# A change to a kernel

A Trainium2 kernel in raw Bass. Each change is traced through the code before it is run; then its result is given, and at the end why.

## The inputs

From the reference program:

~~~python
D_MODEL = 2048
BATCH = 1
SEQ = 256
DEPTH = 1
D_RNN = 2048
N_RNN_BLOCKS = 8
RNN_BLOCK = D_RNN // N_RNN_BLOCKS
CONV_WIDTH = 4
LRU_C = 8.0
N_Q_HEADS = 32
N_KV_HEADS = 4
HEAD_DIM = 64
Q_GROUP = N_Q_HEADS // N_KV_HEADS
WINDOW = 128
ATTN_BLOCK = 128
ROPE_THETA = 10000.0
D_FF = 4 * D_MODEL
RMS_EPS = 1e-6
NEG_INF = -1e30
IN_SPLITS = (D_RNN, D_RNN, N_Q_HEADS * HEAD_DIM, N_KV_HEADS * HEAD_DIM, N_KV_HEADS * HEAD_DIM, D_MODEL, D_MODEL)
IN_OFFSETS = tuple(int(o) for o in np.cumsum(IN_SPLITS)[:-1])
D_IN = int(sum(IN_SPLITS))
ATT_HEADS = 8
ATT_QK_DIM = 64
ATT_V_DIM = 2 * ATT_QK_DIM
D_ATT = ATT_HEADS * ATT_V_DIM
D_ATT_QK = ATT_HEADS * 2 * ATT_QK_DIM
Q_BLOCK = 128
D_SSM = D_MODEL // 2
SSM_GROUP = 16
SSM_GROUPS = D_SSM // SSM_GROUP
SSM_STATE = 64
DT_MIN = 1e-3
DT_MAX = 1e-1
IN_SIZES = (D_ATT_QK, D_ATT_QK, D_ATT, D_ATT, D_SSM, D_SSM, D_MODEL, D_MODEL)
N_IN = sum(IN_SIZES)
_drawn_inputs = setup_inputs
def setup_inputs(seed=0):
    out = dict(first_inputs(seed))
    for name, value in second_inputs(seed + 1).items():
        if name != "x":
            out[name + "_2"] = value
    return out
def setup_inputs(seed=0):
    import zlib
    import numpy as np
    out = dict(_drawn_inputs(seed))
    spreads = {}
    factors = {'b_rg_a': 8.0,
     'b_rg_x': 8.0,
     'attn_sinks': 3.726,
     'ln_gain_2': 8.0,
     'q_norm_gain_2': 8.0,
     'k_norm_gain_2': 8.0,
     'lambda_q1_2': 8.0,
     'lambda_k1_2': 8.0,
     'lambda_q2_2': 64.0,
     'lambda_k2_2': 64.0,
     'subln_gain_2': 64.0,
     'ssm_lambda_re_2': 64.0,
     'ssm_lambda_im_2': 64.0,
     'ssm_log_dt_2': 64.0,
     'ssm_b_re_2': 64.0,
     'ssm_b_im_2': 64.0,
     'ssm_c_re_2': 64.0,
     'ssm_c_im_2': 64.0,
     'ssm_d_2': 7.525,
     'w_glu_2': 3.001,
     'b_glu_2': 64.0}
    for name, (base, spread) in spreads.items():
        noise = np.random.default_rng([zlib.crc32(name.encode()), seed]).standard_normal(out[name].shape)
        drawn = base * np.exp(spread * noise) if base else spread * noise
        out[name] = __import__('jax').numpy.asarray(drawn.astype(out[name].dtype))
    for name, factor in factors.items():
        out[name] = (out[name] * factor).astype(out[name].dtype)
    return out
~~~

## The kernel

This version passes the check below. Parts that the changes do not touch are left out, as marked.

~~~python
from contextlib import ExitStack, contextmanager
import numpy as np
import concourse.bass as bass
from concourse import mybir
P = 128
F32 = mybir.dt.float32
F32R = mybir.dt.float32r
I32 = mybir.dt.int32
ALU = mybir.AluOpType
ACT = mybir.ActivationFunctionType
AX = mybir.AxisListType
ds = bass.ds
SEQ, D, DFF = 256, 2048, 8192
TT = SEQ // P
KT = D // P
NC = 512
QPC = NC // P
RING = 4
LEAD = RING - 1
NH = D // NC
# ... lines 21 to 30 left out
class Chain:
    def __init__(self, eng, sem):
        self.eng, self.sem, self.base, self.n, self.at, self.per = eng, sem, 0, 0, None, 0
# ... lines 34 to 37 left out
    def wait(self):
        value = self.base + self.n
        self.eng.wait_ge(self.sem, value if self.at is None else self.at * self.per + value)
    def link(self, ins):
        self.mark(ins)
        self.wait()
# ... lines 44 to 47 left out
        self.at, self.per, self.n = i, per, 0
# ... lines 49 to 51 left out
        self.at, self.n = None, 0
FIRST_ROWS = [("norm_mix_pre", 16), ("conv_w", 64), ("conv_b", 16), ("b_rg_a", 16), ("b_rg_x", 16)]
SECOND_ROWS = [("lru_lambda", 16), ("norm_mlp_pre", 16), ("ln_gain_2", 16), ("ssm_d_2", 8), ("b_glu_2", 8),
               ("ssm_lambda_re_2", 32), ("ssm_lambda_im_2", 32)]
def columns(rows):
    at, out = 0, {}
    for name, n in rows:
        out[name] = at
        at += n
# ... lines 61 to 66 stand in the diff
            return ctx.enter_context(nc.sbuf_tensor(name, shape, dt))
        def two_views(name, shape):
            with nc.sbuf_tensor(name + "_f", shape, F32) as plain:
                pass
            return plain, sb(name + "_r", shape, F32R)
        def ps(name, shape):
            return ctx.enter_context(nc.psum_tensor(name, shape, F32))
        def sem(name):
            return ctx.enter_context(nc.semaphore(name))
# ... lines 76 to 78 left out
        h_hi = sb("h_hi", [P, KT, SEQ], F32R)
        h_lo = sb("h_lo", [P, KT, SEQ], F32R)
# ... lines 81 to 87 left out
        stg = sb("stg", [P, TT, NC])
        tmp = sb("tmp", [P, TT, NC])
        tmp2 = sb("tmp2", [P, TT, NC])
        pt1 = sb("pt1", [P, P])
        pt2 = sb("pt2", [P, P])
        ident = sb("ident", [P, P])
        cosb = sb("cosb", [P, TT, 32])
        sinb = sb("sinb", [P, TT, 32])
        small = sb("small", [P, 64])
        keep = sb("keep", [P, 2, SEQ])
# ... lines 98 to 100 left out
        sinks = sb("sinks", [P, 32])
# ... lines 102 to 105 left out
        freq = sb("freq", [P, 32])
# ... lines 107 to 109 left out
        s5p = sb("s5p", [P, 12, 32])
# ... lines 111 to 119 left out
        gains2 = sb("gains2", [P, 2])
        sub_gain = sb("sub_gain", [P, P])
        acc = [ps(f"acc{n}", [P, 2 * NC]) for n in range(2)]
# ... lines 123 to 129 left out
        tps_free = sem("tps_free")
        side_landed = sem("side_landed")
# ... lines 132 to 137 stand in the diff
        ang_ready, sin_ready, lam_exp = sem("ang_ready"), sem("sin_ready"), sem("lam_exp")
        e_lam_ready, lam_ready = sem("e_lam_ready"), sem("lam_ready")
        a_chain, v_chain, g_chain = sem("a_chain"), sem("v_chain"), sem("g_chain")
# ... lines 141 to 168 left out
        o2_ready, o2_sq, o_ms, o_rstd = sem("o2_ready"), sem("o2_sq"), sem("o_ms"), sem("o_rstd")
        z2_ready, gated = sem("z2_ready"), sem("gated")
# ... lines 171 to 176 stand in the diff
        o_xr, o_yr, o_q = 0, D, 2 * D
        o_k = 3 * D
# ... lines 179 to 183 left out
        S = KT // 2
        K8 = 8
        PAIR = S + K8 // 2
        U_KV, U_QX = 0, 1
        U_YR = U_QX + 2 * NH
# ... lines 189 to 204 left out
        T_MIX = T_QX + NH
        T_MLP_IN = T_MIX + NH
        T_MLP = T_MLP_IN + NH
        T_N2 = T_MLP + 4 * NH
        T_A = T_N2 + NH
        T_B = T_A
        H_X, H_MIX, H_MLP_IN, H_MLP = 0, NH, 2 * NH, 3 * NH
# ... lines 212 to 231 left out
        lam_rows = slab_h[:, 0:1, :].rearrange("p k c -> p (k c)").rearrange("p (n d) -> p n d", n=4)
# ... lines 233 to 264 left out
        xc4 = stg[:, :, :].rearrange("p t (k c) -> p (t k) c", c=SEQ)
        xr_c = i4
        yr_c = [k_t[:, :, :], xc4]
        rec4 = tmp[:, :, :].rearrange("p t (k c) -> p (t k) c", c=SEQ)
        a4 = tmp2[:, :, :].rearrange("p t (k c) -> p (t k) c", c=SEQ)
# ... lines 270 to 275 stand in the diff
            x_view = slab_i[:, :, :].rearrange("p (t k) c -> p t (k c)", t=TT)
            def load(weights, col, k0, g, s):
                if not isinstance(g, int) or g >= RING:
                    sp.wait_ge(lo_ready, g - LEAD)
                src = weights[k0 * P:(k0 + 2) * P, col]
                sp.dma_start(raw[:, s % RING, :, :], src.rearrange("(t p) n -> p t n", p=P)).then_inc(raw_landed[s % RING], 16)
            def unit(weights, col, g0, k_tiles=KT, k0=0):
                for s in range(k_tiles // 2):
                    load(weights, col, k0 + 2 * s, g0 + s, s)
            def past(i, stride, const):
                return i * stride + (const - stride)
            for c in range(NH):
                at = slice(c * NC, (c + 1) * NC)
                sp.dma_start(x_view[:, :, at], x_in[:, :, at]).then_inc(x_landed[c], 16)
                if c < LEAD:
# ... lines 291 to 296 stand in the diff
            with sp.Fori(1, 3) as i:
                for j in range(2):
                    unit(w_in, ds(past(i, 2 * NC, o_yr + j * NC), NC), past(i, 2 * S, (U_YR + j) * S))
            with sp.Fori(1, NH + 1) as i:
                for j, (w, o) in enumerate(((w_in, o_gr), (a["w_rnn_proj"][0], 0), (w_in, o_ga), (a["w_attn_proj"][0], 0))):
                    unit(w, ds(past(i, NC, o), NC), past(i, 4 * S, (U_MIX + j) * S))
            with sp.Fori(1, 3) as i:
                for j in range(2):
                    unit(a["w_out"][0], ds(past(i, 2 * NC, j * NC), NC), past(i, 2 * S, (U_OUT + j) * S))
            with sp.Fori(1, NH + 1) as f:
                for j in range(4):
                    unit(w_up, ds(past(f, D, j * NC), NC), past(f, 8 * S, (U_MLP + j) * S))
                for j in range(4):
                    for s in range(S):
                        sp.wait_ge(lo_ready, past(f, 8 * S, (U_MLP + 4 + j) * S + s - LEAD))
# ... lines 312 to 323 left out
            for o, w, g in ((o_gssm, w_pssm, G_A), (o_gatt, w_patt, G_B)):
                with sp.Fori(1, NH + 1) as i:
                    unit(w_in2, ds(past(i, NC, o), NC), past(i, PAIR, g))
                    unit(w, ds(past(i, NC, 0), NC), past(i, PAIR, g + S), K8)
            for c in range(NH):
                unit(w_out2, slice(c * NC, (c + 1) * NC), G_O + c * S)
            out_view = out[0].rearrange("(t p) d -> p t d", p=P)
            for c in range(NH):
                at = slice(c * NC, (c + 1) * NC)
                sp.wait_ge(x_final, c + 1)
                sp.dma_start(out_view[:, :, at], x_view[:, :, at]).then_inc(out_landed, 16)
            sp.wait_ge(out_landed, 16 * NH)
        @block.gpsimd
        def _(pool):
            chain = Chain(pool, g_chain)
# ... lines 339 to 358 stand in the diff
            chain.link(pool.affine_select(out=mask[:, P:3 * P], in_=mask[:, P:3 * P], compare_op=ALU.is_ge, fill=NEG,
                                          base=P, pattern=[[-1, 2 * P]], channel_multiplier=1))
            pool.affine_select(out=mask[:, P:3 * P], in_=mask[:, P:3 * P], compare_op=ALU.is_ge, fill=NEG,
                               base=WINDOW - P - 1, pattern=[[1, 2 * P]], channel_multiplier=-1).then_inc(mask_ready, 1)
# ... lines 363 to 368 stand in the diff
                chain.link(pool.tensor_tensor(t_low[:, :], t_row, phi[:, 1, 0:1].broadcast_to([P, SEQ]), ALU.mult))
                chain.link(pool.tensor_tensor(turn_f, turn_f, k_round, ALU.subtract))
# ... lines 371 to 377 left out
            for n in range(5):
# ... lines 379 to 384 stand in the diff
                                pool.dma_start(rgw[c % 2][g][:, 2 * b:2 * b + 2, :],
                                               a[name][0][2 * c + b].rearrange("(k p) c -> p k c", p=P))\
                                    .then_inc(rgw_landed[c % 2], 16)
                    def normalise(i, c, p):
                        pool.wait_ge(total_ready, lin(i, 4, 4 * c + p + 1))
                        for t, at in ((0, slice(0, P)), (1, slice(P, 3 * P))):
                            r_ = att[:, 2 * p:2 * p + 2, 10 + t:11 + t].broadcast_to([P, 2, at.stop - at.start])
# ... lines 392 to 395 left out
                    def conv(c, k):
                        late = 3 - k
                        if k == 3:
# ... lines 399 to 403 left out
                            chain.wait()
# ... lines 405 to 434 left out
                    pool.dma_start(slab_f[:, 0:8, :].rearrange("p k c -> p (k c)"),
                                   a["norm_mix_post"].broadcast_to([P, D])).then_inc(post_landed, 16)
                    pool.dma_start(slab_f[:, 8:16, :].rearrange("p k c -> p (k c)"),
                                   a["norm_mlp_post"].broadcast_to([P, D])).then_inc(post_landed, 16)
# ... lines 439 to 443 left out
                    pool.tensor_copy(keep[:, 0, :], keep[:, 1, :].bitcast(I32)).then_inc(t_ready, 1)
# ... lines 445 to 512 left out
        def _(act):
# ... lines 514 to 516 left out
            def split_hi(i, stride, const, j):
                act.wait_ge(raw_landed[j % RING], lin(i, stride // RING * 16, 16 * ((const + j) // RING + 1)))
                if i is not None or const + j >= RING:
                    act.wait_ge(pe_used, lin(i, stride, const + j - LEAD))
                nc.scalar.activation(w_hi[:, j % RING], raw[:, j % RING], ACT.Copy).then_inc(hi_ready, 1)
            def steps(i, stride, const, hooks=None, subgroups=S, start=0):
                for j in range(start, subgroups):
                    split_hi(i, stride, const, j + LEAD)
                    for f in (hooks or {}).get(j, []):
                        f()
            def unit_over(i, stride, const):
                act.wait_ge(pe_used, lin(i, stride, const + S))
            def evac_hi(dest, t_index, scale=1.0):
                act.wait_ge(tps_ready, t_index)
                settle()
                if isinstance(scale, float):
                    nc.scalar.activation(dest, feat(tps), ACT.Copy, scale=scale).then_inc(tps_hi, 1)
                    return
                for b in range(QPC):
# ... lines 536 to 558 stand in the diff
                        act.wait_ge(x_half, {0: 0, T_MLP_IN: NH, T_N2: 2 * NH}[t0] + c + 1)
                    for b in (2 * half, 2 * half + 1):
                        at = c * QPC + b
                        ins = nc.scalar.activation(h_hi[:, at, :], x_bank(c, b), ACT.Copy, scale=col[:, at:at + 1])
                    ins.then_inc((x_half_hi, tps_hi)[half], 1)
            def x_squares(c, first_x):
                if first_x is None:
                    act.wait_ge(x_landed[c], 16)
                else:
                    act.wait_ge(x_new, first_x + c + 1)
# ... lines 569 to 573 left out
            def rotary_sines():
# ... lines 575 to 577 left out
            def exponentials():
                act.wait_ge(lam_exp, 1)
                nc.scalar.activation(lam4[:, 2:4], lam4[:, 0:2], ACT.Exp)
                nc.scalar.activation(s5p[:, 2, :], s5p[:, 9, :], ACT.Exp).then_inc(lam_exp, 1)
                nc.scalar.activation(lru[:, 1, :], lru[:, 0, :], ACT.Exp, scale=-1.0).then_inc(e_lam_ready, 1)
            def row_copy(index):
# ... lines 584 to 599 stand in the diff
            steps(None, 0, U_KV * S, hooks, start=2)
            unit_over(None, 0, U_KV * S)
            act.wait_ge(rstd_ready, 1)
            for t in range(TT):
                ins = nc.scalar.activation(v_tok[:, t, :], tok(acc[0])[:, t, SEQ:2 * SEQ], ACT.Copy, scale=rstd[:, t:t + 1])
            ins.then_inc(v_ready, 1)
            def attention(i, c):
                def q_copy():
                    act.wait_ge(tps_ready, lin(i, 1, c + T_QX + 1))
                    settle()
                    nc.scalar.activation(k_c[:, :].unsqueeze(1), k_t[:, span(i, 1, c), :], ACT.Copy)
                    nc.scalar.activation(v_c, v_tok[:, :, span(i, 64, 64 * c, 64)], ACT.Copy)
                    nc.scalar.activation(q_c, feat(tps), ACT.Copy).then_inc(tps_free, 1)
# ... lines 613 to 624 left out
                def pt_copy(p):
                    act.wait_ge(pt_done, lin(i, 4, 4 * c + p + 1))
                    nc.scalar.activation(prob_t[p % 2], turned_p, ACT.Copy).then_inc(pt_copied, 1)
                def y_hi(p):
                    act.wait_ge(pv_done, lin(i, 4, 4 * c + p + 1))
                    settle()
                    nc.scalar.activation(slab_fr[:, span(i, QPC, QPC * c + p), :].rearrange("p o (t c) -> p (o t) c", t=TT),
                                         y_banks, ACT.Copy).then_inc(att_hi, 1)
                places = [(2, q_copy)]
                for p, at in enumerate(SOFT_AT):
                    places += [(at + 1, lambda p=p: exps(p)), (Y_ATT_AT[p] - 1, lambda p=p: pt_copy(p)), (Y_ATT_AT[p], lambda p=p: y_hi(p))]
                return placed(places, S, 2)[0]
# ... lines 637 to 643 stand in the diff
                steps(i, 2 * S, (U_QX + 2) * S, beside_q)
            beside_xr, beside_yr = attention(None, NH - 1)
            steps(None, 0, (U_QX + 2 * NH - 1) * S, beside_xr)
            def y_high(c):
                act.wait_ge(y_ready, 2 * c + 2)
                nc.scalar.activation(slab_er[:, c * QPC:(c + 1) * QPC, :], a4, ACT.Copy).then_inc(y_hi_ready, 1)
# ... lines 650 to 662 left out
            def decays(c):
                chain.wait()
# ... lines 665 to 706 left out
            def s5_trig_():
# ... lines 708 to 710 left out
                nc.scalar.activation(s5p[:, 6, :], s5p[:, 4, :], ACT.Sin).then_inc(s5_trig, 1)
# ... lines 712 to 735 left out
            def mlp_units(f, b):
                def whole_turns(j):
# ... lines 738 to 742 left out
                    nc.scalar.activation(k_round, k_round, ACT.Copy, bias=-ROUND).then_inc(k_ready, 1)
                def halves(j):
# ... lines 745 to 749 left out
                    nc.scalar.activation(table[:, 0, :], sq5, ACT.Copy, scale=-2.0, bias=1.0).then_inc(half_ready, 1)
# ... lines 751 to 801 left out
            def b_copy(c):
                act.wait_ge(b_turned, c + 1)
                nc.scalar.activation(b_t, tps[:, 0:2 * P].rearrange("p (n c) -> p n c", n=2), ACT.Copy).then_inc(b_copied, 1)
# ... lines 805 to 809 left out
            def gelu5(c):
                act.wait_ge(y5_read, c + 1)
                chain.link(nc.scalar.activation(u_feat[:, c, :], y5, ACT.Gelu_apprx_tanh))
                nc.scalar.activation(slab_fr[:, c, :], u_feat[:, c, :], ACT.Copy).then_inc(yg_ready, 1)
# ... lines 814 to 842 left out
            for c in range(2):
# ... lines 844 to 852 left out
                nc.scalar.activation(slab_fr[:, 8 + c * QPC:8 + (c + 1) * QPC, :], rec4, ACT.Copy).then_inc(glu_hi, 1)
# ... lines 854 to 868 left out
            def w_copy(n):
                act.wait_ge(w2_turned, n + 1)
                nc.scalar.activation(w_t, tps[:, 0:3 * P], ACT.Copy).then_inc(w2_copied, 1)
# ... lines 872 to 883 left out
            def y2_high(i):
                act.wait_ge(y2_turned, i + 1)
                nc.scalar.activation(slab_fr[:, 2 * i:2 * i + 2, :], feat(tps)[:, 0:2, :], ACT.Copy).then_inc(y2_hi, 1)
# ... lines 887 to 923 left out
        def _(dve):
            chain = Chain(dve, v_chain)
            V = nc.vector
            def split_lo(i, stride, const, j):
                dve.wait_ge(hi_ready, lin(i, stride, const + j + 1))
                V.tensor_tensor(w_lo[:, j % RING], raw[:, j % RING], w_hi[:, j % RING].bitcast(F32), ALU.subtract)\
                    .then_inc(lo_ready, 1)
            def steps(i, stride, const, hooks=None, subgroups=S, start=0):
                for j in range(start, subgroups):
                    split_lo(i, stride, const, j + LEAD)
                    for f in (hooks or {}).get(j, []):
                        f()
            def unit_over(i, stride, const):
                dve.wait_ge(pe_used, lin(i, stride, const + S))
            def evac_lo(hi, lo, hi_index, scale=1.0):
                dve.wait_ge(tps_hi, hi_index)
                if isinstance(scale, float):
                    V.scalar_tensor_tensor(lo, feat(tps), scale, hi.bitcast(F32), ALU.mult, ALU.subtract)\
                        .then_inc(tps_free, 1)
# ... lines 943 to 946 left out
                ins.then_inc(tps_free, 1)
            def mean_square(columns, sq_index):
                dve.wait_ge(sq_ready, sq_index)
                if columns > 1:
                    chain.link(V.tensor_reduce(small[:, 8:10], ssq[:, :, 0:columns], AX.X, ALU.add))
                    src = small[:, 8:10]
                else:
                    src = ssq[:, :, 0]
                V.tensor_scalar(small[:, 4:6], src, 1.0 / D, EPS, ALU.mult, ALU.add).then_inc(ms_ready, 1)
            def reduce_angle(x, k, r):
                chain.link(V.tensor_scalar(k, x, 1.0 / TWO_PI, ROUND, ALU.mult, ALU.add))
                chain.link(V.tensor_scalar(k, k, ROUND, None, ALU.subtract))
                chain.link(V.scalar_tensor_tensor(r, k, -PI_A, x, ALU.mult, ALU.add))
# ... lines 960 to 967 stand in the diff
                        dve.wait_ge(x_half_hi, {H_X: 0, H_MLP_IN: NH, H_N2: 2 * NH}[hi_index] + c + 1)
                    for b in (2 * half, 2 * half + 1):
# ... lines 970 to 978 stand in the diff
                dve.wait_ge(side_landed, 64)
                chain.mark(V.tensor_copy(small[:, 2:4], small[:, 0:2].bitcast(I32)))
                chain.link(V.tensor_copy(keep[:, 1, :], keep[:, 0, :].bitcast(I32)))
                chain.mark(V.tensor_scalar(keep[:, 1, :], keep[:, 1, :], 0.0, 1.0, ALU.is_equal, ALU.mult))
                for t in range(TT):
                    chain.mark(V.tensor_scalar(pi2[:, 2, t * 32:(t + 1) * 32], freq[:, :], small[:, 2 + t:3 + t], None, ALU.mult))
                chain.wait()
# ... lines 986 to 992 stand in the diff
                                           ALU.mult, ALU.add))
                chain.mark(V.tensor_scalar(neg_sinks, sinks[:, :], -1.0, None, ALU.mult))
                dve.wait_ge(rstd_ready, 1)
                chain.mark(V.tensor_scalar(half_rstd, rstd, 0.5, None, ALU.mult))
# ... lines 997 to 1002 stand in the diff
                log_dt = s5p[:, 10:12, :].rearrange("p a t -> p (a t)").rearrange("p (t h) -> p t h", h=2)
                for h in range(2):
                    chain.mark(V.tensor_copy(s5p[64 * h:64 * h + 64, 9, :], log_dt[64 * h:64 * h + 64, :, h]))
                for n in range(2):
                    chain.mark(V.tensor_tensor(lam_rows[:, 2 * n, :], lam_rows[:, 2 * n, :], lam_rows[:, 2 * n + 1, :], ALU.mult))
                groups = ident[:, :].rearrange("p (a g c) -> p a g c", g=2, c=16)
                for g in range(2):
                    chain.mark(V.tensor_reduce(parity[:, g:g + 1], groups[:, :, g, :], AX.XY, ALU.add))
                chain.wait()
                for n in range(2):
                    ins = V.tensor_reduce(lam4[:, n:n + 1], lam_rows[:, 2 * n, :], AX.X, ALU.add)
                ins.then_inc(lam_exp, 1)
            def softplus():
# ... lines 1016 to 1033 left out
            def rotate(bank, heads, t, dest, twice):
                x = bank[:, t, 0:heads * 64].rearrange("p (h u f) -> p h u f", u=2, f=32)
                cos = cosb[:, t:t + 1, :].unsqueeze(1).broadcast_to([P, heads, 2, 32])
                sin = sinb[:, t:t + 1, :].unsqueeze(1).broadcast_to([P, heads, 2, 32])
# ... lines 1038 to 1041 left out
                for d in dest:
                    chain.mark(V.tensor_tensor(d[:, :, 0, :], xc[:, :, 0, :], xs[:, :, 1, :], ALU.subtract))
                    ins = V.tensor_tensor(d[:, :, 1, :], xc[:, :, 1, :], xs[:, :, 0, :], ALU.add)
                    if d is not dest[-1] or not twice:
                        chain.mark(ins)
# ... lines 1047 to 1064 stand in the diff
            ins.then_inc(stg_ready, 1)
            dve.wait_ge(stg_ready, T_K + 1)
            dve.sem_inc(acc_free[0], 1)
            def rotate_q(i, c):
                unit_over(i, 2 * S, (U_QX + 2 * c) * S)
                if i is None:
                    dve.wait_ge(tps_ready, T_K + 1)
                for t in range(TT):
                    ins = rotate(tok(acc[1]), 8, t, [stg[:, t, :].rearrange("p (h u f) -> p h u f", u=2, f=32)],
# ... lines 1074 to 1077 left out
            def attention(i, c):
# ... lines 1079 to 1099 left out
                for p, at in enumerate(SOFT_AT):
                    places += [(at, lambda p=p: soft(p)), (at + 2, lambda p=p: totals(p)), (Y_ATT_AT[p], lambda p=p: y_lo(p))]
                return placed(places, S, 2)[0]
            def xr_out(i, c):
                unit_over(i, 2 * S, (U_QX + 1 + 2 * c) * S)
                rows_ = row[:, :].unsqueeze(1).broadcast_to([P, QPC, SEQ])
# ... lines 1106 to 1112 stand in the diff
                    beside_xr, beside_q = attention(i, 0)
                    steps(i, 2 * S, (U_QX + 1) * S, beside_xr)
                    beside_q[0] = [lambda: xr_out(i, 0)] + beside_q.get(0, [])
                    steps(i, 2 * S, (U_QX + 2) * S, beside_q)
                    rotate_q(i, 1)
            beside_xr, beside_yr = attention(None, NH - 1)
            steps(None, 0, (U_QX + 2 * NH - 1) * S, beside_xr)
            beside_yr[0] = [lambda: xr_out(None, NH - 1)] + beside_yr.get(0, [])
            no_reset = keep[:, 0:1, :].broadcast_to([P, QPC, SEQ])
            reset = keep[:, 1:2, :].broadcast_to([P, QPC, SEQ])
            def decay(c):
                chain.wait()
# ... lines 1125 to 1128 left out
            def states(c):
                dve.wait_ge(root_ready, c + 1)
                dve.wait_ge(xc_read, c + 1)
                chain.wait()
# ... lines 1133 to 1147 left out
            for c in range(NH):
                u = U_YR + c
                steps(None, 0, u * S, beside_recurrence(c - 1) if c else beside_yr)
                if c == 0:
                    dve.wait_ge(tps_free, T_QX + NH)
                unit_over(None, 0, u * S)
                rows_ = row[:, :].unsqueeze(1).broadcast_to([P, QPC, SEQ])
                V.tensor_tensor(yr_c[c % 2], feat(acc[u % 2]), rows_, ALU.mult).then_inc(acc_free[u % 2], 1)
            def mix_unit(i, c, n, hooks=None):
# ... lines 1157 to 1163 left out
                if n == 3:
                    dve.wait_ge(acc_free[u % 2], lin(i, 2, u // 2 + 1))
                    dve.wait_ge(tps_ready, lin(i, 1, T_MIX + c))
                    V.tensor_tensor(stg[:, :, :], tmp[:, :, :], tmp2[:, :, :], ALU.add).then_inc(stg_ready, 1)
            def mix_low(i, c):
                at = span(i, QPC, QPC * c, QPC)
                dve.wait_ge(tps_hi, lin(i, 1, H_MIX + c + 1))
                V.scalar_tensor_tensor(slab_gr[:, at, :], feat(tps), 0.5, slab_dr[:, at, :].bitcast(F32),
                                       ALU.mult, ALU.subtract).then_inc(tps_free, 1)
# ... lines 1173 to 1211 left out
            def b_bar():
# ... lines 1213 to 1224 left out
                chain.wait()
# ... lines 1226 to 1268 left out
            def mlp_units(f, b):
                for n in range(8):
# ... lines 1271 to 1286 left out
                    if n < 4:
                        dve.wait_ge(acc_free[u % 2], lin(f, 4, u // 2 + 1))
                        dve.wait_ge(tps_ready, lin(f, 4, T_MLP + 4 * b + n))
                        V.tensor_tensor(stg[:, :, :], tmp[:, :, :], tmp[:, :, :], ALU.mult).then_inc(stg_ready, 1)
                    elif b == 0:
                        unit_over(f, 8 * S, u * S)
                        V.tensor_copy(e_tok[:, :, at], tok(acc[u % 2])).then_inc(acc_free[u % 2], 1)
# ... lines 1294 to 1319 left out
            rows = row[:, :].unsqueeze(1).broadcast_to([P, QPC, SEQ])
# ... lines 1321 to 1324 left out
            def z_out(c):
# ... lines 1326 to 1328 left out
                V.tensor_tensor(z_lin, feat(acc[(U_ZS + c) % 2]), rows, ALU.mult).then_inc(acc_free[(U_ZS + c) % 2], 1)
# ... lines 1330 to 1332 left out
            def rotate_in(n):
# ... lines 1334 to 1338 left out
                V.tensor_tensor(t2, bu, tables[n % 4][:, 1:2, :].broadcast_to([P, 2, SEQ]), ALU.mult).then_inc(rot_ready, 1)
# ... lines 1340 to 1399 left out
            def soft2(n):
# ... lines 1401 to 1412 left out
                chain.wait()
# ... lines 1414 to 1416 left out
                chain.wait()
# ... lines 1418 to 1440 left out
            def gate(n):
                h, of = n % 2, att2_of[n % 2]
                dve.wait_ge(o_rstd, n + 1)
                chain.wait()
# ... lines 1445 to 1471 left out
            def merge(i, c):
# ... lines 1473 to 1478 left out
                V.tensor_tensor(stg[:, :, :], tmp[:, :, :], e_tok[:, :, span(i, NC, NC * c, NC)], ALU.add).then_inc(stg_ready, 1)
            def merged_low(i, c):
                at = span(i, QPC, QPC * c, QPC)
                dve.wait_ge(tps_hi, lin(i, 1, H_B + c + 1))
                V.scalar_tensor_tensor(slab_gr[:, at, :], feat(tps), 0.5, slab_dr[:, at, :].bitcast(F32),
                                       ALU.mult, ALU.subtract).then_inc(tps_free, 1)
# ... lines 1485 to 1490 left out
            for c in range(NH):
# ... lines 1492 to 1495 left out
                V.tensor_tensor(x_tok[:, :, at], x_tok[:, :, at], tok(acc[(U_O + c) % 2]), ALU.add).then_inc(x_final, 1)
# ... lines 1497 to 1500 left out
        def _(pe):
            T = nc.tensor
            def unit(i, g_stride, g0, u_stride, u, hi, lo, by_feature=False, hooks=None, before=None, k_tiles=KT):
                par = u % 2
                hooks, before = hooks or {}, before or {}
                if i is not None or u >= 2:
                    pe.wait_ge(acc_free[par], lin(i, u_stride // 2, u // 2))
                for s in range(k_tiles // 2):
                    for f in before.get(s, []):
                        f()
                    pe.wait_ge(lo_ready, lin(i, g_stride, g0 + s + 1))
                    for e in range(2):
                        k = 2 * s + e
                        first, last = k == 0, k == k_tiles - 1
                        wh, wl = w_hi[:, s % RING, e, :], w_lo[:, s % RING, e, :]
                        if by_feature:
                            for m in range(QPC):
                                o = acc[par][:, m * SEQ:(m + 1) * SEQ]
                                c = slice(m * P, (m + 1) * P)
                                T.matmul(o, wh[:, c], hi[:, k, :], start=first and m % 2 == 0, stop=False,
                                         skip_group_check=True)
                                T.matmul(o, wh[:, c], lo[:, k, :], start=False, stop=False, skip_group_check=True)
                                ins = T.matmul(o, wl[:, c], hi[:, k, :], start=False, stop=last, skip_group_check=True)
                        else:
                            for t in range(TT):
                                o = acc[par][:, t * NC:(t + 1) * NC]
                                c = slice(t * P, (t + 1) * P)
                                T.matmul(o, hi[:, k, c], wh, start=first, stop=False)
                                T.matmul(o, hi[:, k, c], wl, start=False, stop=False)
                                ins = T.matmul(o, lo[:, k, c], wh, start=False, stop=last)
                        if e == 1:
                            ins.then_inc(pe_used, 1)
                        for f in hooks.get(k, []):
                            f()
            def turn(i, stride, t_index, blocks=QPC):
                pe.wait_ge(stg_ready, lin(i, stride, t_index + 1))
                if i is not None or t_index:
                    pe.wait_ge(tps_free, lin(i, stride, t_index))
                for t in range(TT):
                    for b in range(blocks):
                        ins = T.transpose(tps[:, b * SEQ + t * P:b * SEQ + (t + 1) * P], stg[:, t, b * P:(b + 1) * P],
                                          ident[:, :])
                ins.then_inc(tps_ready, 1)
            def turn_x(c, t0, first_x):
                if first_x is None:
                    pe.wait_ge(x_landed[c], 16)
                else:
                    pe.wait_ge(x_new, first_x + c + 1)
                if t0 or c >= 2:
                    pe.wait_ge(tps_free, t0 + max(c - 1, 0))
                for half, done in enumerate((x_half, tps_ready)):
                    for t in range(TT):
                        for b in (2 * half, 2 * half + 1):
                            ins = T.transpose(x_bank(c, b)[:, t * P:(t + 1) * P],
                                              x_tok[:, t, c * NC + b * P:c * NC + (b + 1) * P], ident[:, :])
# ... lines 1556 to 1567 stand in the diff
                for t in range(TT):
# ... lines 1569 to 1580 stand in the diff
                        pe.wait_ge(tps_free, lin(i, 1, c + T_QX + 1))
                    else:
                        pe.wait_ge(sc_read, lin(i, 4, 4 * c + p))
                    for t in range(TT):
                        for n in range(2):
                            at = slice(64 * n, 64 * n + 64)
                            ins = T.matmul(side[n][:, t * P:t * P + (t + 1) * P], q_c[at, p, t * P:(t + 1) * P],
# ... lines 1588 to 1611 left out
            pe.wait_ge(tps_free, T_K + 1)
# ... lines 1613 to 1649 left out
            for c in range(NH):
                unit(None, 0, (U_OUT + c) * S, 0, U_OUT + c, slab_dr, slab_gr,
                     hooks={5: [lambda: turn(None, 0, T_MIX + NH - 1)]} if c == 0 else None,
                     before={6: [lambda: pe.wait_ge(tps_free, T_MIX + NH)]} if c == 0 else None)
            for c in range(2):
                turn_x(c, T_MLP_IN, 0)
            def mlp_units(f, b):
                for n in range(8):
                    hooks = {5: [lambda c=n - 1: turn(f, 4, T_MLP + 4 * b + c)]} if 1 <= n <= 4 else None
                    before = {6: [lambda: pe.wait_ge(tps_free, lin(f, 4, T_MLP + 4 * b + 4))]} if n == 4 else None
# ... lines 1660 to 1750 left out
            def by_v2(n):
# ... lines 1752 to 1757 left out
                T.matmul(tps[:, 5 * P:6 * P], w_t[:, 2 * P:3 * P], v[1], start=False, stop=True).then_inc(o2_ready, 1)
# ... lines 1759 to 1780 left out
            pe.wait_ge(tps_free, T_B)
# ... lines 1782 to 1787 left out
            for c in range(NH):
                unit(None, 0, G_O + c * S, 0, U_O + c, slab_dr, slab_gr,
                     hooks={5: [lambda: turn(None, 0, T_B + NH - 1)]} if c == 0 else None,
                     before={6: [lambda: pe.wait_ge(tps_free, T_B + NH)]} if c == 0 else None)
_OUTS = [((1, SEQ, D), "float32")]
def kernel(**inputs):
# ... lines 1794 to 1803 left out
    freq = (_np.float32(10000.0) ** (-_np.arange(0, 64, 2, dtype=_np.float32) / _np.float32(64))).astype(_np.float32)
# ... lines 1805 to 1811 left out
~~~

## The check

Each version is built for the chip and then run in the instruction-level simulator with its race detector on. The run must end, and the outputs must be finite and agree with the reference within bounds. A version can fail by a data race, a semaphore race, a deadlock, NaN or inf, wrong values, a read of memory that it has not written, or a refusal by the build. The simulator fills memory that was never written with NaN and refuses most reads of bytes that still belong to an earlier tile.

## Change 1, to the kernel above

~~~diff
--- before.py
+++ after.py
@@ -61,6 +61,7 @@
     assert at <= P
     return out
 COL1, COL2 = columns(FIRST_ROWS), columns(SECOND_ROWS)
+OTHER_ROWS = FIRST_ROWS[1:]
 def griffin_block_then_ssm_block(nc, a, inv_freq, out):
     with ExitStack() as ctx:
         def sb(name, shape, dt=F32):
@@ -132,6 +133,7 @@
         post_landed, lam_landed, b_landed = sem("post_landed"), sem("lam_landed"), sem("b_landed")
         out_landed = sem("out_landed")
         x_landed = [sem(f"x_landed{c}") for c in range(NH)]
+        gain_landed = sem("gain_landed")
         rows_landed = [sem(f"rows_landed{n}") for n in range(2)]
         ident_ready, pt_ready, cols_ready = sem("ident_ready"), sem("pt_ready"), sem("cols_ready")
         mask_ready, mask2_ready, v_ready = sem("mask_ready"), sem("mask2_ready"), sem("v_ready")
@@ -171,6 +173,7 @@
         y2_turned, y2_hi, y2_out = sem("y2_turned"), sem("y2_hi"), sem("y2_out")
         x_final = sem("x_final")
         x_half, x_half_hi, e_final = sem("x_half"), sem("x_half_hi"), sem("e_final")
+        x_half_lo = sem("x_half_lo")
         w_in, w_up, w_down = a["w_in"][0], a["w_mlp_up"][0], a["w_mlp_down"][0]
         w_in2, w_glu = a["w_in_2"][0], a["w_glu_2"][0]
         w_patt, w_pssm, w_out2 = a["w_proj_att_2"][0], a["w_proj_ssm_2"][0], a["w_out_2"][0]
@@ -270,6 +273,18 @@
         rstd, half_rstd = small[:, 6:8], small[:, 10:12]
         row = t_low
         block = ctx.enter_context(nc.Block())
+        def load_rows(eng, rows, tile, landed):
+            at = sum(n for _, n in FIRST_ROWS[:1]) if rows is OTHER_ROWS else 0
+            for name, n in rows:
+                src = a[name]
+                if name == "conv_w":
+                    src = src[0].rearrange("w (r c) -> (w r) c", c=P)
+                elif len(src.shape) == 3:
+                    src = src[0].rearrange("(r g) s -> r (g s)", g=2)
+                else:
+                    src = src[0].rearrange("(r c) -> r c", c=P)
+                eng.dma_start(stg[at:at + n, tile, 0:P], src).then_inc(landed, 16)
+                at += n
         @block.sync
         def _(sp):
             x_in = a["x"][0].rearrange("(t p) d -> p t d", p=P)
@@ -291,6 +306,8 @@
                     load(w_in, slice(o_k, o_k + NC), 2 * c, U_KV * S + c, c)
             for s in range(LEAD, S):
                 load(w_in, slice(o_k, o_k + NC), 2 * s, U_KV * S + s, s)
+                if s == LEAD:
+                    load_rows(sp, SECOND_ROWS, 1, rows_landed[1])
             with sp.Fori(1, NH + 1) as i:
                 unit(w_in, ds(past(i, NC, o_q), NC), past(i, 2 * S, U_QX * S))
                 unit(w_in, ds(past(i, NC, o_xr), NC), past(i, 2 * S, (U_QX + 1) * S))
@@ -339,20 +356,6 @@
             chain.link(pool.memset(ident[:], 0.0))
             pool.affine_select(out=ident[:], in_=ident[:], compare_op=ALU.not_equal, fill=1.0, base=0,
                                pattern=[[-1, P]], channel_multiplier=1).then_inc(ident_ready, 1)
-            pool.dma_start(freq[:], inv_freq.rearrange("(o f) -> o f", o=1).broadcast_to([P, 32])).then_inc(side_landed, 16)
-            pool.dma_start(sinks[:], a["attn_sinks"].broadcast_to([P, 32])).then_inc(side_landed, 16)
-            pool.dma_start(small[:, 0:2].bitcast(I32), a["positions"][0].rearrange("(t p) -> p t", p=P),
-                           allow_slow_non_contiguous=True).then_inc(side_landed, 16)
-            pool.dma_start(keep[:, 0, :].bitcast(I32), a["positions"].broadcast_to([P, SEQ])).then_inc(side_landed, 16)
-            for n, name in enumerate(("q_norm_gain_2", "k_norm_gain_2")):
-                for h in range(2):
-                    pool.dma_start(gains2[64 * h:64 * h + 64, n:n + 1], a[name].rearrange("o d -> d o"),
-                                   allow_slow_non_contiguous=True).then_inc(lam_landed, 16)
-            pool.dma_start(sub_gain[:], a["subln_gain_2"].broadcast_to([P, P])).then_inc(lam_landed, 16)
-            pool.dma_start(s5p[:, 10:12, :].rearrange("p a t -> p (a t)"),
-                           a["ssm_log_dt_2"].broadcast_to([P, 64])).then_inc(lam_landed, 16)
-            for n, name in enumerate(("lambda_q1_2", "lambda_k1_2", "lambda_q2_2", "lambda_k2_2")):
-                pool.dma_start(lam_rows[:, n, :], a[name].broadcast_to([P, 64])).then_inc(lam_landed, 16)
             chain.link(pool.memset(mask[:], 0.0))
             chain.link(pool.affine_select(out=mask[:, 0:P], in_=mask[:, 0:P], compare_op=ALU.is_ge, fill=NEG,
                                           base=0, pattern=[[-1, P]], channel_multiplier=1))
@@ -363,6 +366,22 @@
             chain.link(pool.memset(neg_half[:], -0.5))
             chain.link(pool.memset(half_pi, float(np.pi / 2)))
             chain.link(pool.memset(c_round, ROUND))
+            pool.wait_ge(x_landed[NH - 1], 16)
+            pool.dma_start(freq[:], inv_freq.rearrange("(o f) -> o f", o=1).broadcast_to([P, 32])).then_inc(side_landed, 16)
+            pool.dma_start(sinks[:], a["attn_sinks"].broadcast_to([P, 32])).then_inc(side_landed, 16)
+            pool.dma_start(small[:, 0:2].bitcast(I32), a["positions"][0].rearrange("(t p) -> p t", p=P),
+                           allow_slow_non_contiguous=True).then_inc(side_landed, 16)
+            pool.dma_start(keep[:, 0, :].bitcast(I32), a["positions"].broadcast_to([P, SEQ])).then_inc(side_landed, 16)
+            def load_lambda():
+                for n, name in enumerate(("q_norm_gain_2", "k_norm_gain_2")):
+                    for h in range(2):
+                        pool.dma_start(gains2[64 * h:64 * h + 64, n:n + 1], a[name].rearrange("o d -> d o"),
+                                       allow_slow_non_contiguous=True).then_inc(lam_landed, 16)
+                pool.dma_start(sub_gain[:], a["subln_gain_2"].broadcast_to([P, P])).then_inc(lam_landed, 16)
+                pool.dma_start(s5p[:, 10:12, :].rearrange("p a t -> p (a t)"),
+                               a["ssm_log_dt_2"].broadcast_to([P, 64])).then_inc(lam_landed, 16)
+                for n, name in enumerate(("lambda_q1_2", "lambda_k1_2", "lambda_q2_2", "lambda_k2_2")):
+                    pool.dma_start(lam_rows[:, n, :], a[name].broadcast_to([P, 64])).then_inc(lam_landed, 16)
             def phase(f, j):
                 pool.wait_ge(k_ready, lin(f, 8, j + 1))
                 chain.mark(pool.tensor_tensor(turn_f, t_row, phi[:, 0, 0:1].broadcast_to([P, SEQ]), ALU.mult))
@@ -379,6 +398,7 @@
                 pool.wait_ge(ms_ready, n + 1)
                 pool.tensor_tensor(small[:, 6:8], small[:, 4:6], neg_half[:, 0:2], ALU.pow).then_inc(rstd_ready, 1)
                 if n == 0:
+                    load_lambda()
                     def load_rg(c):
                         for g, name in enumerate(("w_rg_a", "w_rg_x")):
                             for b in range(2):
@@ -536,23 +556,15 @@
                     ins = nc.scalar.activation(dest[:, b, :], tps[:, b * SEQ:(b + 1) * SEQ], ACT.Copy,
                                                scale=scale[:, b:b + 1])
                 ins.then_inc(tps_hi, 1)
-            for rows, tile in ((FIRST_ROWS, 0), (SECOND_ROWS, 1)):
-                at = 0
-                for name, n in rows:
-                    src = a[name]
-                    if name == "conv_w":
-                        src = src[0].rearrange("w (r c) -> (w r) c", c=P)
-                    elif len(src.shape) == 3:
-                        src = src[0].rearrange("(r g) s -> r (g s)", g=2)
-                    else:
-                        src = src[0].rearrange("(r c) -> r c", c=P)
-                    act.dma_start(stg[at:at + n, tile, 0:P], src).then_inc(rows_landed[tile], 16)
-                    at += n
+            load_rows(act, FIRST_ROWS[:1], 0, gain_landed)
+            load_rows(act, OTHER_ROWS, 0, rows_landed[0])
             def pt_copy_(n):
-                act.wait_ge(pt_ready, n + 1)
-                nc.scalar.activation((pt1, pt2)[n][:, :], acc[1][:, n * NC:n * NC + P], ACT.Copy).then_inc(cols_ready, 1)
-            def x_high(c, t0, col):
-                for half in range(2):
+                act.wait_ge(pt_ready, n + 2)
+                at = ((KT, P), (0, P))[n]
+                nc.scalar.activation((pt1, pt2)[n][:, at[0]:at[1]], acc[1][:, (1 - n) * NC + at[0]:(1 - n) * NC + at[1]],
+                                     ACT.Copy).then_inc(cols_ready, 1)
+            def x_high(c, t0, col, halves=(0, 1)):
+                for half in halves:
                     if half:
                         act.wait_ge(tps_ready, t0 + c + 1)
                     else:
@@ -584,16 +596,18 @@
                 act.wait_ge(row_ready, index)
                 nc.scalar.activation(row[:, :], side[0][:, 0:SEQ], ACT.Copy).then_inc(row_copied, 1)
             mix_gain = pt1[:, COL1["norm_mix_pre"]:COL1["norm_mix_pre"] + KT]
-            pt_copy_(0)
+            act.wait_ge(pt_ready, 1)
+            nc.scalar.activation(pt1[:, 0:KT], acc[1][:, 0:KT], ACT.Copy).then_inc(cols_ready, 1)
             act.wait_ge(cols_ready, 1)
-            x_high(0, 0, mix_gain)
-            split_hi(None, 0, 0, 0)
-            split_hi(None, 0, 0, 1)
+            for half in range(2):
+                x_high(0, 0, mix_gain, (half,))
+                split_hi(None, 0, 0, half)
             x_high(1, 0, mix_gain)
             split_hi(None, 0, 0, 2)
             hooks = {s: [lambda c=s - 1: x_squares(c, None)] for s in range(1, 5)}
-            hooks[2].append(lambda: pt_copy_(1))
-            hooks[5] = [rotary_sines]
+            hooks[2].append(lambda: pt_copy_(0))
+            hooks[3].append(lambda: pt_copy_(1))
+            hooks[6] = [rotary_sines]
             for c in range(2, NH):
                 x_high(c, 0, mix_gain)
                 steps(None, 0, U_KV * S, hooks, c - 1, start=c - 2)
@@ -637,7 +651,7 @@
             def k_copy():
                 act.wait_ge(tps_ready, T_K + 1)
                 nc.scalar.activation(k_t[:, :, :], feat(tps), ACT.Copy).then_inc(tps_free, 1)
-            steps(None, 0, U_QX * S, {1: [exponentials], 3: [lambda: row_copy(1)], 5: [k_copy]})
+            steps(None, 0, U_QX * S, {3: [lambda: row_copy(1)], 4: [exponentials], 5: [k_copy]})
             with act.Fori(0, NH - 1) as i:
                 beside_xr, beside_q = attention(i, 0)
                 steps(i, 2 * S, (U_QX + 1) * S, beside_xr)
@@ -960,8 +974,8 @@
                 chain.link(V.scalar_tensor_tensor(r, k, -PI_B, r, ALU.mult, ALU.add))
                 chain.link(V.scalar_tensor_tensor(r, k, -PI_C, r, ALU.mult, ALU.add))
                 return V.tensor_scalar(r, r, SAFE_PI, -SAFE_PI, ALU.min, ALU.max)
-            def x_low(c, hi_index, col):
-                for half in range(2):
+            def x_low(c, hi_index, col, halves=(0, 1)):
+                for half in halves:
                     if half:
                         dve.wait_ge(tps_hi, hi_index + c + 1)
                     else:
@@ -970,9 +984,9 @@
                         at = c * QPC + b
                         ins = V.scalar_tensor_tensor(h_lo[:, at, :], x_bank(c, b), col[:, at:at + 1],
                                                      h_hi[:, at, :].bitcast(F32), ALU.mult, ALU.subtract)
-                ins.then_inc(tps_free, 1)
+                    ins.then_inc((x_half_lo, tps_free)[half], 1)
             def rotary_angles():
-                dve.wait_ge(cols_ready, 2)
+                dve.wait_ge(cols_ready, 3)
                 lam = pt2[:, COL2["lru_lambda"]:COL2["lru_lambda"] + KT]
                 chain.link(V.tensor_scalar(lru[:, 2, :], lam, -1.0, None, ALU.mult))
                 chain.link(V.tensor_tensor(lru[:, 0, :], lam, lru[:, 2, :], ALU.max))
@@ -986,7 +1000,7 @@
                 chain.mark(V.tensor_scalar(keep[:, 0, :], keep[:, 1, :], -1.0, 1.0, ALU.mult, ALU.add))
                 chain.mark(V.tensor_scalar(half_b[:, :], pt1[:, COL1["b_rg_a"]:COL1["b_rg_a"] + 32], 0.5, None, ALU.mult))
                 reduce_angle(pi2[:, 2, :], pi2[:, 3, :], pi2[:, 0, :]).then_inc(ang_ready, 1)
-            def cosines_and_lambda():
+            def cosines():
                 dve.wait_ge(sin_ready, 1)
                 chain.link(V.tensor_tensor(pi2[:, 4, :], pi2[:, 1, :], pi2[:, 1, :], ALU.mult))
                 chain.link(V.tensor_scalar(cosb[:, :, :].rearrange("p t f -> p (t f)"), pi2[:, 4, :], -2.0, 1.0,
@@ -997,6 +1011,7 @@
                 for t in range(TT):
                     for b in (cosb, sinb):
                         chain.mark(V.tensor_scalar(b[:, t, :], b[:, t, :], rstd[:, t:t + 1], None, ALU.mult))
+            def lambdas():
                 dve.wait_ge(lam_landed, 160)
                 chain.mark(V.tensor_scalar(half_glu[:, :], pt2[:, COL2["b_glu_2"]:COL2["b_glu_2"] + 8], 0.5, None, ALU.mult))
                 chain.mark(V.tensor_scalar(sub_gain[:, :], sub_gain[:, :], 0.5 * (1.0 - 0.2), None, ALU.mult))
@@ -1047,18 +1062,19 @@
                 return ins
             mix_gain = pt1[:, COL1["norm_mix_pre"]:COL1["norm_mix_pre"] + KT]
             dve.wait_ge(cols_ready, 1)
-            x_low(0, H_X, mix_gain)
-            split_lo(None, 0, 0, 0)
-            split_lo(None, 0, 0, 1)
+            for half in range(2):
+                x_low(0, H_X, mix_gain, (half,))
+                split_lo(None, 0, 0, half)
             x_low(1, H_X, mix_gain)
             split_lo(None, 0, 0, 2)
-            hooks = {3: [rotary_angles], 5: [lambda: mean_square(NH, 1)], 6: [cosines_and_lambda]}
+            hooks = {4: [rotary_angles], 5: [lambda: mean_square(NH, 1)], 7: [cosines]}
             for c in range(2, NH):
                 x_low(c, H_X, mix_gain)
                 steps(None, 0, U_KV * S, hooks, c - 1, start=c - 2)
             steps(None, 0, U_KV * S, hooks, start=2)
             dve.sem_inc(stg_ready, NH)
             dve.wait_ge(v_ready, 1)
+            chain.wait()
             for t in range(TT):
                 both = stg[:, t, :].rearrange("p (h e u f) -> p h e u f", e=2, u=2, f=32)
                 ins = rotate(tok(acc[0]), 4, t, [both[:, :, e] for e in range(2)], t == TT - 1)
@@ -1106,7 +1122,7 @@
                 dve.wait_ge(row_copied, 1)
                 dve.wait_ge(conv_ready, lin(i, 1, c + 1))
                 V.tensor_tensor(xr_c, feat(acc[0]), rows_, ALU.mult).then_inc(acc_free[0], 1)
-            steps(None, 0, U_QX * S, {2: [softplus]})
+            steps(None, 0, U_QX * S, {3: [lambdas], 5: [softplus]})
             rotate_q(None, 0)
             with dve.Fori(0, NH - 1) as i:
                 with chain.loop(i, NH - 1, 19):
@@ -1556,12 +1572,15 @@
                     ins.then_inc(done, 1)
             pe.wait_ge(ident_ready, 1)
             def turn_rows(n):
-                pe.wait_ge(rows_landed[n], 16 * len((FIRST_ROWS, SECOND_ROWS)[n]))
-                T.transpose(acc[1][:, n * NC:n * NC + P], stg[:, n, 0:P], ident[:, :]).then_inc(pt_ready, 1)
+                pe.wait_ge(rows_landed[n], 16 * len((OTHER_ROWS, SECOND_ROWS)[n]))
+                T.transpose(acc[1][:, (1 - n) * NC:(1 - n) * NC + P], stg[:, n, 0:P], ident[:, :]).then_inc(pt_ready, 1)
             def x_as_it_comes(t0, first_x):
-                at = {2 * c: [lambda c=c: pe.wait_ge(tps_free, t0 + c + 1)] for c in range(NH)}
-                for c in range(NH - 2):
-                    at[2 * c + 1] = [lambda c=c: turn_x(c + 2, t0, first_x)]
+                half0 = {0: 0, T_MLP_IN: NH, T_N2: 2 * NH}[t0]
+                at = {2 * c: [lambda c=c: pe.wait_ge(x_half_lo, half0 + c + 1)] for c in range(NH)}
+                for c in range(NH):
+                    at[2 * c + 1] = [lambda c=c: pe.wait_ge(tps_free, t0 + c + 1)]
+                    if c < NH - 2:
+                        at[2 * c + 1].append(lambda c=c: turn_x(c + 2, t0, first_x))
                 return at
             def rstd_row(index):
                 pe.wait_ge(rstd_ready, index)
@@ -1569,12 +1588,15 @@
                     ins = T.matmul(side[0][:, t * P:(t + 1) * P], rstd[:, t:t + 1].broadcast_to([P, P]), ident[:, :],
                                    start=True, stop=True)
                 ins.then_inc(row_ready, 1)
-            turn_rows(0)
+            def turn_gain():
+                pe.wait_ge(gain_landed, 16)
+                T.transpose(acc[1][:, 0:KT], stg[0:KT, 0, 0:P], ident[0:KT, 0:KT]).then_inc(pt_ready, 1)
+            turn_gain()
             for c in range(2):
                 turn_x(c, 0, None)
-            unit(None, 0, U_KV * S, 0, U_KV, h_hi, h_lo, hooks={4: [lambda: turn_rows(1)]},
+            unit(None, 0, U_KV * S, 0, U_KV, h_hi, h_lo, hooks={4: [lambda: turn_rows(0)], 6: [lambda: turn_rows(1)]},
                  before=x_as_it_comes(0, None))
-            pe.wait_ge(cols_ready, 2)
+            pe.wait_ge(cols_ready, 3)
             def attention(i, c):
                 def scores(p):
                     if p == 0:
~~~

### Trace

1. The diff, in order.
- Module: `OTHER_ROWS = FIRST_ROWS[1:]`.
- New semaphores `gain_landed`, `x_half_lo`.
- `load_rows` writes `stg[at:at+n, tile, 0:P]`.
- SP loads `SECOND_ROWS` to tile 1 after `s == LEAD`.
- Pool: side DMAs moved behind `x_landed[NH - 1]`; the lambda DMAs moved into `load_lambda`, called at `n == 0`.
- ACT: gain and other rows loaded apart; `pt_copy_` has new banks and waits; `x_high` takes halves; hooks 2, 3, 6; `exponentials` moved from step 1 to 4.
- DVE: `x_low` takes halves and increments `x_half_lo` then `tps_free`; `cols_ready` 3; `cosines` and `lambdas` split; added `chain.wait()`; `softplus` moved from 2 to 5.
- PE: `turn_gain`, `turn_rows` with swapped banks, `x_as_it_comes` by halves, `cols_ready` 3.

2. Row offsets. FIRST_ROWS is 16+64+16+16+16 = 128. The gain fills partitions 0–15 at `at` 0. `rows is OTHER_ROWS` holds at the ACT call, so conv_w starts at 16, then 80, 96, 112, ending at 128. SECOND_ROWS is 16+16+16+8+8+32+32 = 128. Every partition that `turn_rows` transposes is therefore written. Waits: `gain_landed` 16 for one DMA, `rows_landed[0]` 64 for four, `rows_landed[1]` 112 for seven. Each is the full total of its semaphore, so no partial fill can meet it. The full-tile transpose of tile 0 also reads the gain rows, and PE passed `gain_landed` earlier in `turn_gain`.

3. `turn_gain`: input `stg[0:KT, 0, 0:P]` is [16,128], identity `ident[0:KT, 0:KT]` is [16,16], output [128,16] at `acc[1][:, 0:KT]`. The contraction is 16 and both operands start at partition 0. This is fp32, written within one bank. The operands are legal.

4. Banks of `acc[1]`, which spans two. `turn_rows(0)` writes at (1-0)*512, bank 1; `turn_rows(1)` writes at 0, bank 0. `pt_copy_(0)` waits `pt_ready` 2 and reads 512+16..512+128 into `pt1[:, 16:128]`. `pt_copy_(1)` waits 3 and reads 0..128 into pt2. The columns agree with COL1 and COL2. Can `turn_rows(1)` overwrite bank 0 while ACT still reads the gain? PE's `before[0]` waits `x_half_lo` 1, which DVE raises only after `cols_ready` 1, the increment on that ACT copy. The PE write comes at k = 6, later. While ACT reads bank 1, PE is in bank 0 of `acc[1]` or elsewhere. After the unit, PE waits `cols_ready` 3 before `acc[1]` is used again. `x_bank` itself is in left-out lines.

5. Half ordering. Chunk c holds k tiles 4c..4c+3, so s = 2c uses blocks 0 and 1, and s = 2c+1 uses blocks 2 and 3. First: s = 0 waits `x_half_lo` 1 and reads h_lo 0, 1. s = 1 waits `tps_free` 1, then `turn_x(2)`, whose own wait is also `tps_free` 1. Middle: s = 3 waits `tps_free` 2, then `turn_x(3)`. Last: s = 7 waits `tps_free` 4 with no turn. The h_hi halves are covered too, since `x_low` waits `x_half_hi` or `tps_hi` first. `tps_free` still rises once per chunk, on half 1. For the later phases `half0` is 4 and 8, matching four calls per phase. The callers there are left out.

6. Does the first unit deadlock? DVE order: half 0, split 0, half 1, split 1, x_low(1), split 2, x_low(2), split 3, x_low(3), split 4. PE at s = 3 needs `lo_ready` 4, which follows x_low(2), which needs `turn_x(2)` from s = 1. x_low(3) needs `turn_x(3)`, issued at s = 3 before the `lo_ready` 4 wait. ACT's split 4 needs `pe_used` 1. ACT hook 2 waits `pt_ready` 2, posted at k = 4 (s = 2), which needs `lo_ready` 3. Hook 3 waits `pt_ready` 3, at k = 6, which needs `lo_ready` 4. DVE has posted both without needing those hooks. SP issues the second rows after load 3, which has no wait. The order advances.

7. DVE hook 4 waits `cols_ready` 3, given by ACT hook 3, and `side_landed` 64 = four DMAs behind `x_landed[3]`, which SP raises unconditionally. Hook 5's mean square needs the squares from ACT hook 4, and ACT's split 7 at that step needs `pe_used` 4. ACT hook 6 waits for the angles from DVE hook 4, and DVE hook 7 waits for the sines. Hook 7 is inside `start=2` to S = 8, so it runs.

8. Could some other reader of pt1 rely on the old `cols_ready` 1 meaning the whole table? The Pool convolution comes after its `ms_ready` 1 wait; that increment follows DVE hook 5, hence `cols_ready` 3 at hook 4. ACT is itself the writer. Any such wait of ACT's on its own second copy is in left-out lines. The printed early readers touch only columns 0–15.

9. The removed join: the old function ended in lambda work whose `chain.wait()` settled the cosb and sinb scalings. The Trainium skill's VectorE page warns that the drain does not make a same-engine read-after-write safe. Here `rotate` is preceded by the added `chain.wait()` after `v_ready`, which waits for every mark so far, the scalings among them.

10. Moved lambda loads: 4 + 1 + 1 + 4 = 10 DMAs, 160, matching `lam_landed, 160`. `lambdas` runs at step 3 of U_QX; pt2 was awaited at `cols_ready` 3. ACT `exponentials` at step 4 waits `lam_exp` 1, raised after the inner `chain.wait()`. `softplus` at DVE step 5 uses ACT's step 4 result; DVE's splits before it need only ACT steps up to 5. Does ACT step 5 `k_copy` block? Its split is issued before the hook, and it needs a PE turn of K from `stg_ready`, raised before this unit. No cycle appears. ACT reads lru after DVE's later `lam_exp`, so that order holds.

11. Does anything else use `slab_h` row 0 between the new DMA and the read in U_QX? The printed lines show only `lam_rows` there in that window; other views of `slab_h` are left out, and the later lifetime is the main unseen exposure. `keep`, `small[:, 0:2]`, `freq` and `sinks` are read by DVE only after `side_landed`; `s5p[:, 10:12]` and `sub_gain` only after `lam_landed`.

12. `stg` tile 1 is read by PE at k = 6. DVE first writes `stg` after `v_ready`, which follows the whole unit, so it does not overwrite the rows. Two more semaphores are added; the total is not printed in full.

13. Weighing: no printed line yields a race, a cycle or a wrong column. The riskiest new access is `turn_rows(1)` over the gain's bank, closed by `pe.wait_ge(x_half_lo, half0 + c + 1)` behind DVE's `cols_ready` 1. What remains is the lifetime of `lam_rows` in `slab_h`. The forecast is that the version passes.

Verdict before the run: it passes the check (chance of passing: 80 in 100).

### Result

The version passed the check.

## Why change 1 passed

A near version failed with a data race:

~~~text
RaceCondition: Single-core race (core 0)
READ(cosb) without proper synchronization with prior op WRITE(cosb) which is DVE instruction #49, but this READ is only synchronized with DVE instructions through #46.
Prior Instruction I-5776 : DVE TensorScalarPtr out=[dt.float32@cosb_set:[[64, 128], [1, 32]]] in=[dt.float32@cosb_set:[[64, 128], [1, 32]], dt.float32@small_set+6:[[64, 128], [1, 1]]] op0=AluOpType.mult reverse0=False op1=AluOpType.bypass reverse1=False apply_transpose=False is_tensor_scalar_addr=False is_scalar_tensor_tensor=False is_tensor_tensor_scan=False negate_second_output=False  update:S[v_chain]++1
[cut]
~~~

From that version to this one:

~~~diff
--- before.py
+++ after.py
@@ -1075,4 +1075,5 @@
             dve.sem_inc(stg_ready, NH)
             dve.wait_ge(v_ready, 1)
+            chain.wait()
             for t in range(TT):
                 both = stg[:, t, :].rearrange("p (h e u f) -> p h e u f", e=2, u=2, f=32)
~~~

The place most easily broken is the first `rotate`, which reads `cosb` and `sinb`. The four scalings `V.tensor_scalar(b[:, t, :], b[:, t, :], rstd[:, t:t + 1], ...)` only mark the chain. Before the change they stood in one function with the lambda work, whose `chain.wait()` before the `lam4` reductions settled them too. The change leaves the scalings in `cosines`, hook 7 of the first unit, and moves that wait into `lambdas`, which runs at step 3 of the next unit, after K has been rotated. The added `chain.wait()` after `dve.wait_ge(v_ready, 1)` now waits for every mark so far.

The near version lacks exactly that line. Its message names a `cosb` write in place, with a scalar from `small_set+6` (the `rstd` columns) and offset 0, so the t = 0 scaling. It is DVE instruction #49, while the read is synchronised only through #46. The message cuts off the reader; likely it is the multiplication by `cos` in `rotate`. `v_ready` comes from ACT and does not cover these DVE writes. The deciding rule is in the message: program order alone does not synchronise a DVE read with an earlier DVE write; the Trainium skill's VectorE page warns likewise that the DRAIN after every DVE op does not make a same-engine read-after-write safe. For the bank swap in `acc[1]`, the `x_half_lo` wait behind `cols_ready` 1 orders the overwrite.

On a chip. No chip run of this version is shown, and a pass in the simulator leaves that open.

The trace in hindsight. Step 9 decided it: it found the join that left with `lambdas` and named the added `chain.wait()` that replaces it. The counts hold: 64 and 112 for the rows, 160 for ten lambda DMAs, `tps_free` 1 and 2 before the turns of chunks 2 and 3. Step 13 named `turn_rows(1)` as the riskiest access; the near version's run points to the `cosb` read of step 9 instead. Steps 4, 5, 8, 11 and 12 leaned on left-out lines: `x_bank`, later callers of `x_as_it_comes`, other readers of pt1, other views of `slab_h`, and the semaphore total. The pass settles these doubts for the simulator and the build.

To carry over. When a DVE function is split and its second half is moved later, find which `chain.wait()` settled the first half's marked writes, and check that a wait still stands before their first DVE reader.
